# A change to a kernel

A Trainium2 kernel in raw Bass. Each change is traced through the code before it is run; then its result is given, and at the end why.

## The inputs

From the reference program:

~~~python
D_MODEL = 1024
BATCH = 1
SEQ = 1024
DEPTH = 1
N_MIXERS = 2
N_SB_LAYERS = (DEPTH + N_MIXERS - 1) // N_MIXERS
N_NSA_LAYERS = DEPTH // N_MIXERS
N_HEADS = 16
HEAD_DIM = 64
MIX_WIDTH = N_HEADS * HEAD_DIM
N_KV_HEADS = 4
GROUP = N_HEADS // N_KV_HEADS
SB_IN = 3 * MIX_WIDTH
NSA_IN = MIX_WIDTH + 6 * N_KV_HEADS * HEAD_DIM + 3 * N_HEADS
D_FF = ((8 * D_MODEL + 2) // 3 + 255) // 256 * 256
PLE_DIM = 256
Q_BLOCK = 128
REL_BUCKETS = 32
REL_MAX_DIST = 128
CMP_LEN = 32
CMP_STRIDE = 16
CMP_HIDDEN = 256
SEL_LEN = 64
SEL_TOPK = 16
WINDOW = 512
FORCED_SCORE = 100.0
EPS = 1e-6
_first_inputs = first_inputs
_narrow_inputs = first_inputs
EXPAND = 2
D_INNER = EXPAND * D_MODEL
D_CONV = D_INNER // 2
D_RET = D_INNER - D_CONV
RET_HEADS = 4
RET_QK_DIM = 256
RET_V_DIM = D_RET // RET_HEADS
CONV_WIDTH = 31
CHUNK = 128
ROPE_BASE = 10000.0
NORM_EPS = 1e-6
N_IN = 3 * D_CONV + 2 * RET_HEADS * RET_QK_DIM + 2 * D_RET
_first_inputs_2 = second_inputs
CHUNK_3 = 64
def setup_inputs(seed=0):
    out = dict(first_inputs(seed))
    for name, value in second_inputs(seed + 1).items():
        if name != "x":
            out[name + "_2"] = value
    for name, value in third_inputs(seed + 2).items():
        if name != "x":
            out[name + "_3"] = value
    return out
def setup_inputs(seed=0):
    import zlib
    import numpy as np
    out = dict(_drawn_inputs(seed))
    spreads = {}
    factors = {'conv_b_3': 2.71, 'ple_norm_w_3': 4.004}
    for name, (base, spread) in spreads.items():
        noise = np.random.default_rng([zlib.crc32(name.encode()), seed]).standard_normal(out[name].shape)
        drawn = base * np.exp(spread * noise) if base else spread * noise
        out[name] = __import__('jax').numpy.asarray(drawn.astype(out[name].dtype))
    for name, factor in factors.items():
        out[name] = (out[name] * factor).astype(out[name].dtype)
    return out
~~~

## The kernel

This version passes the check below. Parts that the changes do not touch are left out, as marked.

~~~python
from contextlib import ExitStack
import numpy as np
import concourse.bass as bass
from concourse import mybir
P = 128
D = 1024
KT = D // P
T = 1024
HALF = T // 2
F32 = mybir.dt.float32
F32R = mybir.dt.float32r
ACT = mybir.ActivationFunctionType
# ... lines 13 to 27 left out
S5_TAU, S5_H, S5_N = 8, 16, 64
S5_GROUPS = D // S5_H
S5_PAIRS = S5_GROUPS // 2
S5_BLOCKS = T // S5_TAU
S5_RUN = 16
S5_RUNS = S5_BLOCKS // S5_RUN
# ... lines 34 to 68 left out
def attention_order():
    unit_of, panel_of, freed, back, fills, n_panels = {}, {}, [], [], {}, 0
    def project(name):
# ... lines 72 to 80 left out
        back.extend({"out": [OUT_BACK] * 2, "half": [HALF_BACK]}.get(kind, [0] * dp))
# ... lines 82 to 114 left out
S5_OUT_AFTER = {n + 8: n for n in range(8)}
DT_TURN, DT_SOFT, DT_DECAY, DEC_SUM = 10, 12, 13, 15
S5_ADD_AFTER = {e + 1: n for e, n in S5_OUT_AFTER.items()}
# ... lines 118 to 159 left out
SUMS_OF = {_name: KT - ADDED_TILES.get(_name, 1) + 1 + (_n == 1) for _name, _n in NORMS}
# ... lines 161 to 195 left out
def build(nc, ins, out, last=None):
    run = [n for n, *_ in PHASES]
    if last:
        run = run[:run.index(last) + 1]
    n_panels = PANEL0[run[-1]] + TURNS[run[-1]] * PANELS[run[-1]]
    ctx = ExitStack()
    with ctx:
        sems = {}
        def S(name):
            if name not in sems:
                sems[name] = ctx.enter_context(nc.semaphore(name))
            return sems[name]
        def sb(name, shape, dt=F32, stack=ctx):
            return stack.enter_context(nc.sbuf_tensor(name, shape, dt))
        def dram(name, shape):
            return nc.dram_tensor(name, shape, F32, kind="Internal").ap()
# ... lines 212 to 234 left out
        s5p = sb("s5p", [P, 2, S5_TAU + 1, S5_PAIRS])
# ... lines 236 to 306 left out
        with ExitStack() as st:
            spill = sb("spill", [P, 2, T], F32, st)
            xc = sb("xc", [P, 2, T + 16], F32, st)
            s5t = sb("s5t", [P, 2, 4, S5_TAU, S5_H], F32, st)
            pb = sb("pb", [P, 2, 4, S5_TAU, S5_H], F32, st)
            w1 = sb("w1", [P, 2, 2, 4, P], F32, st)
            dt_rows = w1[0:SSD_HEADS, 0, :, :, :].rearrange("p c q n -> p (c q n)")
            w3 = sb("w3", [P, 2, 8, S5_TAU, S5_H], F32, st)
            s5q = sb("s5q", [P, 2, S5_PAIRS, S5_RUN], F32, st)
            gm = sb("gm", [P, 8, S5_H], F32, st)
            b0 = sb("b0", [P, 2, 4, S5_H], F32, st)
            bm = sb("bm", [P, 2, 4, S5_H], F32, st)
            bc = sb("bc", [P, KT, 4, 4, S5_H], F32, st)
            u5 = sb("u5", [P, S5_GROUPS, S5_BLOCKS], F32, st)
            dec = sb("dec", [P, 3, CHUNKS, SSD_HEADS], F32, st)
        s5 = h[:, :, :].rearrange("p k t -> p (k t)").rearrange("p (c q b) -> p c q b", c=2, q=S5_PAIRS)
        with ExitStack() as st:
            f = sb("f", [P, 2, 16, P], F32, st)
            zf = sb("zf", [P, 2, KT, P], F32, st)
            xt = sb("xt", [P, D], F32, st)
            bt = sb("bt", [P, SSD_GROUPS * P], F32, st)
            xd = sb("xd", [P, D], F32, st)
            xe = sb("xe", [P, D], F32, st)
# ... lines 330 to 333 left out
            state = sb("state", [P, D], F32, st)
            ys = sb("ys", [P, D], F32, st)
            dd = sb("dd", [P, KT, P], F32, st)
            gz = sb("gz", [P, D], F32, st)
            sq2 = sb("sq2", [P, D], F32, st)
# ... lines 339 to 351 left out
        y_spill = dram("y_spill", [D, S5_TAU, S5_BLOCKS])
# ... lines 353 to 408 left out
        def _(sp):
            for s in range(2):
                sp.dma_start(raw[:, s].rearrange("p k n -> p (k n)"), wstream[s]).then_inc(S(f"panel_in{s}"), 16)
            def stream(first, last):
                with sp.Fori(first // 2, last // 2) as i:
                    for s in range(2):
                        sp.wait_ge(S("panel_split"), i * 4 + (2 * s - 2))
                        sp.dma_start(raw[:, s].rearrange("p k n -> p (k n)"), wstream[i * 2 + s]).then_inc(
                            S(f"panel_in{s}"), 16)
            def stream_one(q):
                sp.wait_ge(S("panel_split"), split_count(q - 2, 1))
                sp.dma_start(raw[:, q % 2].rearrange("p k n -> p (k n)"), wstream[q]).then_inc(
                    S(f"panel_in{q % 2}"), 16)
            def stream_around(first, last):
                for p in SPLIT_TOGETHER:
                    if p + 4 <= last:
# ... lines 425 to 429 left out
                stream(first, last)
            if "s5_z" not in run:
                stream_around(2, n_panels)
            else:
                q0 = PANEL0["s5_u"] + 4
                stream_around(2, q0)
                sp.wait_ge(S("norm_low"), SPLIT0["second_final"] + 2 * KT)
                sp.dma_start(bc[:, :, :, :, :].rearrange("p n a q h -> p n (a q h)"),
                             ins["s5_bc"].rearrange("n p a q h -> p n (a q h)")).then_inc(S("bc_in"), 16)
                u_channels = spills[0:KT].rearrange("k p x -> (k p) x").rearrange(
                    "(g h) (t b) -> h g t b", h=S5_H, t=S5_TAU)
                q1 = PANEL0["xbc_first"] + 2
                for q in range(q0, q1 + 6):
                    if q == q1:
                        for m in range(2):
                            sp.wait_ge(S(f"spilled{m}"), 4 * 16)
                    for tau in {q1: [0], q1 + 1: [1, 2], q1 + 2: [3, 4], q1 + 3: [5, 6], q1 + 4: [7]}.get(q, []):
                        sp.dma_start(u5[tau * S5_H:(tau + 1) * S5_H, :, :], u_channels[:, :, tau, :]
                                     ).then_inc(S("u5_in"), 16)
                    stream_one(q)
                q2 = PANEL0["ssd_out"] + 2
                stream(q1 + 6, q2)
                for c in range(CHUNKS):
                    for m in range(2 if c == 0 else 0):
                        sp.wait_ge(S(f"spilled{m}"), 16 * 19)
                    if c >= 2:
                        sp.wait_ge(S("gz_ready"), c - 1)
                    t = slice(c * P, (c + 1) * P)
                    sp.dma_start(f[:, c % 2], spills[3 * KT:3 * KT + 16, :, t].rearrange("k p t -> p k t")
                                 ).then_inc(S(f"f_in{c % 2}"), 16)
                    for m in range(2 if c == 0 else 0):
# ... lines 461 to 466 stand in the diff
        def _(pool):
            nc.gpsimd.memset(eps[:, :], EPS).then_inc(S("eps"), 1)
            def split(panel, freed, back, gains=None, halves=range(2)):
                slot = panel.b % 2
                pool.wait_ge(S(f"panel_in{slot}"), panel.half(1) * 16)
                if gains is not None:
                    pool.wait_ge(S("setup"), 32)
                    nc.gpsimd.tensor_tensor(raw[:, slot], raw[:, slot],
                                            col(gains, 0, KT).unsqueeze(2).broadcast_to([P, KT, P]), ALU.mult
                                            ).then_inc(S("panel_weighed"), 1)
                if gains is not None:
                    pool.wait_ge(S("panel_weighed"), Count(panel.i, panel.c, panel.b - PANEL0["ssd_out"]).value(1))
                for part in halves:
                    k = slice(part * SLABS, (part + 1) * SLABS)
                    if freed is not None and part == 0:
# ... lines 482 to 504 left out
            for name in run:
# ... lines 506 to 508 left out
                if n > 1:
                    for i in range(1, n):
                        last = None if i == 1 else i - 1
                        turn(name, i, [(units(name, i) + (freed_after(name, last, dp - 2 + m) - UNITS[name]),
# ... lines 513 to 516 left out
        def _(pe):
# ... lines 518 to 578 left out
            def s5_kernel(n):
# ... lines 580 to 589 left out
                for p in range(4):
                    for par in range(2):
                        rows = slice(par * S5_N, (par + 1) * S5_N)
                        for c in range(2):
                            mm = nc.tensor.matmul(banks[6 + par][:, p * S5_H:(p + 1) * S5_H],
                                                  pb[rows, c, p, :, :], bm[rows, c, p, :], start=c == 0, stop=c == 1)
                mm.then_inc(S("gm_done"), 1)
            def s5_inputs(n):
                pe.wait_ge(S("w1_ready"), n + 1)
                pe.wait_ge(S("u5_in"), S5_TAU * 16)
                if n:
                    pe.wait_ge(S("s5_stored"), n)
                for p in range(4):
                    for c in range(2):
                        for par in range(2):
                            rows = slice(par * S5_N, (par + 1) * S5_N)
                            mm = nc.tensor.matmul(banks[4 + c][rows, p * P:(p + 1) * P], w1[:, n % 2, c, p, rows],
                                                  u5[:, 8 * n + 2 * p + par, :], start=True, stop=True,
                                                  skip_group_check=True)
                mm.then_inc(S("s5_in"), 1)
                pe.wait_ge(S("w3_in"), n * 128 + 128)
                pe.wait_ge(S("gm_ready"), min(n + 2, KT))
                if n:
                    pe.wait_ge(S("s5_local_added"), n)
                for q in range(8):
                    mm = nc.tensor.matmul(banks[6 + q // 4][:, q % 4 * P:(q % 4 + 1) * P], w3[:, n % 2, q, :, :],
                                          u5[:, 8 * n + q, :], start=True, stop=True)
                mm.then_inc(S("s5_local"), 1)
            def s5_outputs(n):
                pe.wait_ge(S("pc_ready"), n + 1)
# ... lines 620 to 626 stand in the diff
                        mm = nc.tensor.matmul(banks[4 + q % 2][:, q // 2 * P + 1:(q // 2 + 1) * P],
                                              pb[rows, c, q // 2, :, :], s5[rows, c, 4 * n + q // 2, 0:S5_BLOCKS - 1],
                                              start=c == 0, stop=c == 1, skip_group_check=True)
                mm.then_inc(S("s5_carried"), 1)
            def norm_sum_wide(name, k):
                last_added = ADDED_TILES[name] - 1
                if k == last_added:
                    pe.wait_ge(S("norm_added"), squares_added(name, k))
                    x = acc
                else:
                    pe.wait_ge(S("norm_square"), SQUARES0[name] + k + 1)
                    x = nb["sq"][:, k % 2, :]
                for th in range(2):
                    mm = nc.tensor.matmul(banks[NORM_BANK.get(name, 2) + th][:, :], M["ones"],
                                          x[:, th * HALF:(th + 1) * HALF], start=k == last_added, stop=k == KT - 1)
                    if th or k == KT - 1:
                        mm.then_inc(S("norm_summed"), 1)
            def norm_sum(name, k):
                last_added = ADDED_TILES.get(name, 1) - 1
# ... lines 646 to 666 left out
            def norm_spread(name, row, bank, sem):
                pe.wait_ge(S("norm_inv"), SECOND_NO[name] + 1)
                for c in range(CHUNKS):
                    mm = nc.tensor.matmul(banks[bank + c // 4][:, c % 4 * P:(c % 4 + 1) * P],
                                          rv[:, row, c:c + 1].broadcast_to([P, P]), M["ident"], start=True, stop=True)
# ... lines 672 to 951 left out
            if "s5_u" in run:
# ... lines 953 to 986 left out
                def within_xbc(e):
                    n = S5_OUT_AFTER.get(e - 2)
# ... lines 989 to 1021 left out
                    nc.tensor.matmul(banks[seg_banks[q]][:, :], M["after"],
                                     mt[:, 4 * q:4 * q + 4, :].rearrange("p h t -> p (h t)"),
                                     start=True, stop=True).then_inc(S("seg_done"), 1)
# ... lines 1025 to 1064 left out
                pe.wait_ge(S("state_ready"), c + 2)
                pe.wait_ge(S("ssd_square"), c + 1)
                for m in range(2):
                    mm = nc.tensor.matmul(banks[7][:, :], M["ones"],
                                          sq2[:, :].rearrange("p (g m t) -> p g m t", g=SSD_GROUPS, m=2)[:, :, m, :],
                                          start=m == 0, stop=m == 1)
                mm.then_inc(S("ssd_sum"), 1)
            def ssd_out_half(m, th):
                bank_free(units("ssd_out") + pair_unit(m, th))
                t = slice(th * HALF, (th + 1) * HALF)
                for k in range(KT):
                    mm = mm3(banks[m][:, :], wh[:, m, k, :], wl[:, m, k, :], xh[:, k, t], xl[:, k, t], k == 0, k == KT - 1)
                    if k == SLABS - 1:
                        mm.then_inc(S("unit_half"), 1)
                mm.then_inc(S("unit_done"), 1)
            if "ssd_out" in run:
# ... lines 1081 to 1086 stand in the diff
                ssd_direct(0)
                for c in range(CHUNKS):
                    ssd_inter(c)
                    if c:
                        ssd_sums(c - 1)
                    ssd_intra(c)
                    ssd_new(c)
                    if c + 1 < CHUNKS:
                        ssd_turn_x(c + 1)
                    ssd_turn_y(c)
                    if c + 1 < CHUNKS:
                        ssd_scores(c + 1)
                        ssd_decays(c + 1)
                        ssd_turn_b(c + 1)
                        ssd_direct(c + 1)
                split_done(panels("ssd_out") + 1, 1)
# ... lines 1103 to 1119 left out
        def _(act):
# ... lines 1121 to 1128 left out
            def norm_square(name, k, src=h):
# ... lines 1130 to 1133 left out
                added = ADDED_TILES.get(name, 0)
# ... lines 1135 to 1139 left out
            def norm_root(name):
                if NORMS_OF[name] == 1:
                    load_functions(EXP_AND_LN)
                    for th in range(2):
                        b = banks[NORM_BANK.get(name, 2) + th][:, :]
                        act.wait_ge(S("norm_summed"), SUMMED0[name] + SUMS_OF[name] - 1 + th)
                        A(b, b, ACT.Ln, bias=eps[:, 0:1], scale=1.0 / D).then_inc(S("norm_root"), 1)
# ... lines 1147 to 1151 left out
                A(rv[:, 0, :], banks[4][:, 0:CHUNKS], ACT.Sqrt, bias=eps[:, 0:1], scale=1.0 / D
                  ).then_inc(S("norm_root"), 1)
                if NORMS_OF[name] == 2:
                    act.wait_ge(S("norm_second"), sum(n == 2 and ROOT0[m] <= ROOT0[name] for m, n in NORMS))
                    A(rv[:, 3, :], rv[:, 2, :], ACT.Sqrt, bias=eps[:, 0:1], scale=1.0 / D
# ... lines 1157 to 1242 left out
            for g in range(STEPS):
# ... lines 1244 to 1252 left out
                if g % 4 == 3:
                    if j >= 2:
                        last = ("out", (j - 2) // 2, 15)
                        act.wait_ge(S("unit_done"), a_unit(last).value(1))
# ... lines 1257 to 1430 left out
            if "pw" in run:
# ... lines 1432 to 1456 left out
                last = turn_unit("pw", "out", 3)
                for k in range(KT):
                    for th in range(2):
                        evicted(act, last + (2 * k + th))
                    norm_square("second_final", k)
                norm_root("second_final")
            def spill_tile(unit, m, th, u, func, permuted):
# ... lines 1464 to 1466 left out
                if permuted:
                    q = S5_BLOCKS // 2
                    o = spill[:, m, :].rearrange("p (t b) -> p b t", t=S5_TAU)[:, th * q:(th + 1) * q, :]
                    b = b.rearrange("p (b t) -> p b t", t=S5_TAU)
# ... lines 1471 to 1497 left out
            if "s5_u" in run:
# ... lines 1499 to 1503 left out
                def s5_kernel(n):
                    act.wait_ge(S("gm_done"), n + 1)
                    if n:
                        act.wait_ge(S("w3_in"), n * 128)
                    for par in range(2):
                        mm = A(gm[:, :, :].rearrange("p (q a) h -> p a q h", a=2)[:, par],
                               banks[6 + par][:, 0:4 * S5_H].rearrange("p (q h) -> p q h", h=S5_H), ACT.Copy)
# ... lines 1511 to 1516 left out
                    for tau in range(S5_TAU):
                        rows = (tau + 1) * S5_H
                        act.dma_start(w3[0:rows, n % 2, :, tau, :], gm[P - rows:P]).then_inc(S("w3_in"), 16)
# ... lines 1520 to 1522 left out
                def s5_inputs(n):
# ... lines 1524 to 1529 left out
                    mm.then_inc(S("s5_stored"), 1)
                def y_store(n):
                    act.wait_ge(S("s5_added"), n + 1)
                    for tau in range(S5_TAU):
                        act.dma_start(y_channels[:, 8 * n:8 * n + 8, tau, :],
                                      u5[tau * S5_H:(tau + 1) * S5_H, 8 * n:8 * n + 8, :]).then_inc(S("y_stored"), 16)
                y_channels = y_spill.rearrange("(g h) t b -> h g t b", h=S5_H)
                def silu(e):
# ... lines 1538 to 1541 left out
                    if e in S5_ADD_AFTER and e < 15:
                        y_store(S5_ADD_AFTER[e])
# ... lines 1544 to 1593 left out
                    take_xbc(e)
                    if e == DT_SOFT:
                        softplus()
                for m in range(2):
                    unit = units("z_last") + 2 * m
                    for th in range(2):
                        produced(act, unit + th)
                        A(z_tiles[m][:, th * HALF:(th + 1) * HALF], banks[th][:, :], ACT.Silu
                          ).then_inc(S(f"bank_free{th}"), 1)
                        if m == 0 and th == 0:
                            silu(15)
                    for th in range(2):
                        evicted(act, unit + th)
                    act.wait_ge(S(f"spilled{m}"), 16 * 19)
                    act.dma_start(spills[KT + 14 + m], z_tiles[m][:, :]).then_inc(S(f"spilled{m}"), 16)
                    if m == 0:
# ... lines 1610 to 1616 stand in the diff
                  ).then_inc(S("dec_ready"), 1)
            def ssd_take_x(c):
                act.wait_ge(S("x_turned"), c + 1)
                if c:
                    act.wait_ge(S("xd_ready"), c)
                for q in range(2):
                    mm = A(xt[:, q * 512:(q + 1) * 512], banks[q][:, :], ACT.Copy)
# ... lines 1624 to 1630 stand in the diff
                    act.wait_ge(S("seg_done"), 4 * c + q + 1)
                    A(lt[:, 4 * q:4 * q + 4, :], banks[seg_banks[q]][:, :].rearrange("p (h t) -> p h t", t=P),
                      ACT.Exp).then_inc(S("lt_ready"), 1)
            def ssd_take_b(c):
                act.wait_ge(S("b_turned"), c + 1)
                if c:
                    act.wait_ge(S("new_done"), c)
                A(bt[:, :], banks[6][:, :], ACT.Copy).then_inc(S("bt_ready"), 1)
            def ssd_square(c):
                act.wait_ge(S("gz_ready"), c + 1)
                if c:
                    act.wait_ge(S("ssd_sum"), c)
                A(sq2[:, :], gz[:, :], ACT.Square).then_inc(S("ssd_square"), 1)
            def ssd_root(c):
                act.wait_ge(S("ssd_sum"), c + 1)
                A(banks[7][:, :], banks[7][:, :], ACT.Ln, bias=eps[:, 0:1], scale=SSD_GROUPS / D
# ... lines 1647 to 1657 left out
                act.dma_start(h[:, :, :], h_spill[:, :, :]).then_inc(S("h_moved"), 16)
                ssd_take_b(0)
                for part in range(2):
                    ssd_steps(1, part)
                for c in range(CHUNKS):
                    if c + 1 < CHUNKS:
                        ssd_take_x(c + 1)
                        ssd_exp(c + 1)
                        ssd_take_b(c + 1)
                    ssd_square(c)
                    if c + 2 < CHUNKS:
                        ssd_steps(c + 2, 0)
                    ssd_root(c)
                    if c + 2 < CHUNKS:
                        ssd_steps(c + 2, 1)
                    ssd_high(c)
# ... lines 1674 to 1679 stand in the diff
                    y5_load(k)
                for k in range(KT):
                    act.wait_ge(S(f"y5_in{k % 2}"), k // 2 * 16 + 16)
                    if k >= 2:
                        act.wait_ge(S("yg_low"), k - 1)
                    A(yg[:, k % 2, :].rearrange("p (b t) -> p b t", t=S5_TAU),
                      y5[:, k % 2, :].rearrange("p (t b) -> p b t", t=S5_TAU), ACT.Gelu_apprx_tanh
                      ).then_inc(S("yg_ready"), 1)
                    act.wait_ge(S("yg_ready"), k + 1)
                    if k + 2 < KT:
                        y5_load(k + 2)
                    A(y5h[:, k, :], yg[:, k % 2, :], ACT.Copy).then_inc(S("yg_high"), 1)
                act.wait_ge(S("yg_low"), KT)
                all_evicted(act, "ssd_out")
                for i in range(4):
# ... lines 1695 to 1716 left out
                last = turn_unit("glu", "out", 3)
                for k in range(KT):
                    for th in range(2):
                        evicted(act, last + (2 * k + th))
# ... lines 1721 to 1729 left out
        def _(dve):
            V = nc.vector
            steps_done = 0
            def link(ins):
                nonlocal steps_done
                steps_done += 1
                ins.then_inc(S("vector_step"), 1)
                dve.wait_ge(S("vector_step"), steps_done)
            def norm_add(name, k):
# ... lines 1739 to 1741 left out
                if k:
                    dve.wait_ge(S("norm_added"), squares_added(name, k - 1))
                    V.tensor_tensor(acc[:, :], acc[:, :], nb["sq"][:, k % 2, :], ALU.add
                                    ).then_inc(S("norm_added"), 1)
                if NORMS_OF[name] == 2:
                    weight = gs[:, second_no[name], 1, k:k + 1]
                    if k:
                        mm = V.scalar_tensor_tensor(acc2[:, :], nb["sq"][:, k % 2, :], weight, acc2[:, :], ALU.mult,
                                                    ALU.add)
# ... lines 1751 to 1763 left out
            def norm_split(name, gain, mode="split", src=h, taken={}):
                hn, n0 = nb["hn"], SPLIT0[name]
                spread = 2 * INV0[name]
                def scale(i):
# ... lines 1768 to 1772 left out
                    V.scalar_tensor_tensor(hn[:, i % 4, :], src[:, k, th * HALF:(th + 1) * HALF], gain(k),
                                           banks[NORM_BANK.get(name, 2) + th][:, :], ALU.mult, ALU.mult
                                           ).then_inc(S("norm_scaled"), 1)
                def low(i):
# ... lines 1777 to 1779 left out
                    if mode == "mod":
                        mm = V.scalar_tensor_tensor(xl[:, k, t], hn[:, i % 4, :], mod[:, k:k + 1],
                                                    xh[:, k, t].bitcast(F32), ALU.add, ALU.subtract)
# ... lines 1783 to 1806 left out
            def add_tiles(unit, gates=None, half_way=None, norm=None, then=None):
                for n in range(KT):
                    if n == KT // 2 and half_way is not None:
                        half_way()
                    for th in range(2):
                        t = slice(th * HALF, (th + 1) * HALF)
                        produced(dve, unit + (2 * n + th))
                        if gates is None:
                            V.tensor_tensor(h[:, n, t], banks[th][:, :], h[:, n, t], ALU.add
                                            ).then_inc(S(f"bank_free{th}"), 1)
                        else:
                            V.scalar_tensor_tensor(h[:, n, t], banks[th][:, :], gates(n), h[:, n, t],
                                                   ALU.mult, ALU.add).then_inc(S(f"bank_free{th}"), 1)
# ... lines 1820 to 1829 left out
            def attn_take(key):
# ... lines 1831 to 1838 left out
                elif kind in ("out", "half"):
                    n, t = u // 2, slice(u % 2 * HALF, (u % 2 + 1) * HALF)
                    produced(dve, a_unit(key))
                    V.tensor_tensor(h[:, n, t], banks[u % 2][:, :], h[:, n, t], ALU.add
                                    ).then_inc(S(f"bank_free{u % 2}"), 1)
            norm_split("mix", gain("norm_mix"), taken={PAIR_TAKEN[1]: lambda: attn_take(("k", 0, 0))})
            TT = V.tensor_tensor
            def complex_product(link, out, x, y, tmp, conj=False, last=None):
                link(TT(tmp[0], x[0], y[0], ALU.mult))
                link(TT(tmp[1], x[1], y[1], ALU.mult))
                link(TT(out[0], tmp[0], tmp[1], ALU.subtract))
                link(TT(tmp[0], x[0], y[1], ALU.mult))
                link(TT(tmp[1], x[1], y[0], ALU.mult))
                if conj:
                    V.scalar_tensor_tensor(out[1], tmp[0], -1.0, tmp[1], ALU.mult, ALU.subtract).then_inc(last, 1)
                else:
                    link(TT(out[1], tmp[0], tmp[1], ALU.add))
            def s5_coefficients():
                k = [s5c[:, j, :] for j in range(12)]
                dve.wait_ge(S("s5_act"), 1)
                link(TT(k[4], k[0], k[3], ALU.mult))
                link(TT(k[6], k[1], k[3], ALU.mult))
                link(V.tensor_scalar(k[9], k[6], 1.0 / TURN, ROUND, ALU.mult, ALU.add))
                link(V.tensor_scalar(k[9], k[9], ROUND, None, ALU.subtract))
                for part in TURN_PARTS:
                    link(V.scalar_tensor_tensor(k[6], k[9], -part, k[6], ALU.mult, ALU.add))
# ... lines 1865 to 1868 left out
                link(TT(k[8], k[8], k[8], ALU.mult))
                link(V.tensor_scalar(k[8], k[8], -2.0, 1.0, ALU.mult, ALU.add))
# ... lines 1871 to 1873 left out
                link(TT(pr[:, 1, :], k[5], k[8], ALU.mult))
                link(TT(pi[:, 1, :], k[5], k[7], ALU.mult))
                for j in range(2, S5_TAU + 1):
                    complex_product(link, (pr[:, j, :], pi[:, j, :]), (pr[:, j - 1, :], pi[:, j - 1, :]),
                                    (pr[:, 1, :], pi[:, 1, :]), (k[9], k[10]))
                link(TT(k[9], k[0], k[0], ALU.mult))
                link(TT(k[10], k[1], k[1], ALU.mult))
                link(TT(k[9], k[9], k[10], ALU.add))
                link(V.reciprocal(k[11], k[9]))
                link(V.tensor_scalar(k[3], pr[:, 1, :], -1.0, None, ALU.add))
                link(TT(k[4], k[3], k[0], ALU.mult))
                link(TT(k[5], pi[:, 1, :], k[1], ALU.mult))
                link(TT(k[4], k[4], k[5], ALU.add))
                link(TT(k[5], pi[:, 1, :], k[0], ALU.mult))
                link(TT(k[6], k[3], k[1], ALU.mult))
                link(TT(k[5], k[5], k[6], ALU.subtract))
                link(TT(k[0], k[4], k[11], ALU.mult))
                link(TT(k[1], k[5], k[11], ALU.mult))
# ... lines 1892 to 1924 left out
            if "ffn_first" in run:
# ... lines 1926 to 1950 left out
                def mod_products(n):
                    dve.wait_ge(S("mod_in"), n * 16 + 16)
                    for k in range(KT):
# ... lines 1954 to 1956 left out
                        else:
                            dve.wait_ge(S("mod_step"), n * 9 + k)
                            mm = V.scalar_tensor_tensor(msum[:, :], rawm[:, k, :], c_, msum[:, :], ALU.mult, ALU.add)
                        mm.then_inc(S("mod_step"), 1)
                def mod_add(n):
# ... lines 1962 to 1967 left out
                    V.tensor_tensor(m_, banks[6][:, 0:2], b_, ALU.add).then_inc(S("mod_step"), 1)
# ... lines 1969 to 1985 left out
            def gate_add(name, g, norm):
                for m in range(2 * KT):
# ... lines 1988 to 1992 left out
                    V.tensor_tensor(h[:, m // 2, t], h[:, m // 2, t], sg[:, m % 2, :], ALU.add
# ... lines 1994 to 2004 left out
            if "conv" in run:
                dve.wait_ge(S("mod_step"), 9 * MOD_BATCHES)
                V.scalar_tensor_tensor(modg[:, :], mod[:, 8:16], 1.0, col("norm_g_2", 0, 8), ALU.add, ALU.mult
# ... lines 2008 to 2029 left out
            def conv_tap(n, k, acc, out):
                for th in range(2):
# ... lines 2032 to 2034 left out
                    if k == 0:
# ... lines 2036 to 2038 left out
                        V.tensor_scalar(o, a_in, w, col("conv_b_2", n), ALU.mult, ALU.add).then_inc(S("conv_step"), 1)
                        continue
                    dve.wait_ge(S("conv_step"), n * CONV_STEPS + (2 * k - 1 + th))
                    if k < CONV_TAPS - 1:
                        V.scalar_tensor_tensor(o, a_in, w, o, ALU.mult, ALU.add).then_inc(S("conv_step"), 1)
                    else:
                        if 2 <= n < KT - 1:
                            dve.wait_ge(S(f"conv_stored{n % 2}"), n // 2 * 16)
                        V.scalar_tensor_tensor(out(th), a_in, w, o, ALU.mult, ALU.add).then_inc(S("conv_done"), 1)
            def last_taps(many):
                nonlocal taps_done
                last = lambda th: last_acc[:, th * HALF:(th + 1) * HALF]
                for k in range(taps_done, min(taps_done + many, CONV_TAPS)):
                    conv_tap(KT - 1, k, last, last)
# ... lines 2053 to 2060 left out
            def conv_total(n):
# ... lines 2062 to 2065 left out
                if n == 0:
                    V.tensor_tensor(acc[:, :], cv[:, tiles[0], :], cv[:, tiles[1], :], ALU.add
# ... lines 2068 to 2070 left out
                V.tensor_tensor(acc[:, :], acc[:, :], cv[:, tiles[n + 1], :], ALU.add).then_inc(S("mean_acc"), 1)
            def retention(n):
                dve.wait_ge(S("tabs_in"), n * 16 + 16)
                for x, dst in enumerate((qr, kr)):
# ... lines 2075 to 2083 left out
                    for th in range(2):
# ... lines 2085 to 2096 left out
                        V.tensor_tensor(dst[:, 1, t], dst[:, 1, t], rt[:, 1, :], ALU.add
# ... lines 2098 to 2110 left out
                for th in range(2):
                    dve.wait_ge(S("ret_sum"), n * 2 + (th + 1))
                    for m in range(2):
                        o = ot[:, m, th * HALF:(th + 1) * HALF]
                        V.scalar_tensor_tensor(o, banks[2 + th][:, :], -1.0 / RET_DIM, o, ALU.mult, ALU.add
                                               ).then_inc(S("o_centered"), 1)
                dve.wait_ge(S("rg_in"), n * 16 + 16)
                for th in range(2):
# ... lines 2119 to 2123 left out
                    for m in range(2):
                        dve.wait_ge(S("r_scaled"), n * 4 + (2 * th + m + 1))
                        V.scalar_tensor_tensor(ot[:, m, t], ot[:, m, t], col("ret_gn_b_2", 2 * n + m), rg[:, m, t],
                                               ALU.add, ALU.mult).then_inc(S("ry_done"), 1)
# ... lines 2128 to 2137 left out
            if "pw" in run:
                for k in range(KT):
                    for th in range(2):
# ... lines 2141 to 2143 left out
                        V.scalar_tensor_tensor(c_, banks[2 + th][:, :], -1.0 / D, c_, ALU.mult, ALU.add
# ... lines 2145 to 2187 left out
            if "s5_u" in run:
# ... lines 2189 to 2195 left out
                small5 = [t[:, 0:4 * S5_H].rearrange("p (q h) -> p q h", q=4) for t in flat5]
                def powers(n, first):
                    r = []
                    for c in range(2):
                        q = s5p[:, c, first:first + S5_TAU, 4 * n:4 * n + 4]
                        q = q if first else q[:, ::-1]
                        r.append(q.rearrange("p a q -> p q a").unsqueeze(3).broadcast_to([P, 4, S5_TAU, S5_H]))
                    return r
                def over_tau(t):
                    return [x.unsqueeze(2).broadcast_to([P, 4, S5_TAU, S5_H]) for x in t]
                def s5_kernel(n):
                    if n:
                        dve.wait_ge(S("gm_done"), n)
                    q = [s5c[:, c, 4 * n:4 * n + 4].unsqueeze(2).broadcast_to([P, 4, S5_H]) for c in range(2)]
                    complex_product(link, (b0[:, 0], b0[:, 1]), q, (bc[:, n, 0], bc[:, n, 1]), small5)
                    link(V.tensor_copy(bm[:, 0], bc[:, n, 2]))
                    complex_product(link, (pb[:, 0], pb[:, 1]), over_tau([b0[:, 0], b0[:, 1]]), powers(n, 0), tmp5)
                    V.tensor_scalar(bm[:, 1], bc[:, n, 3], -1.0, None, ALU.mult).then_inc(S("pb_ready"), 1)
                def s5_local(n):
                    dve.wait_ge(S("s5_local"), n + 1)
                    for q in range(8):
                        d_ = col("s5_D_3", 8 * n + q)
                        mm = V.scalar_tensor_tensor(u5[:, 8 * n + q, :], u5[:, 8 * n + q, :], d_,
                                                    banks[6 + q // 4][:, q % 4 * P:(q % 4 + 1) * P], ALU.mult, ALU.add)
                    mm.then_inc(S("s5_local_added"), 1)
# ... lines 2221 to 2226 stand in the diff
                    dve.wait_ge(S("s5_carried"), n + 1)
                    for par in range(2):
                        y = u5[:, 8 * n + par:8 * n + 8:2, 1:]
                        mm = TT(y, y, banks[4 + par][:, :].rearrange("p (g b) -> p g b", b=P)[:, :, 1:], ALU.add)
# ... lines 2231 to 2237 stand in the diff
                    link(TT(t1, a[0], old, ALU.mult))
# ... lines 2239 to 2245 stand in the diff
                    advance(runs[:, :, :, :, j], runs[:, :, :, :, j - 1], a, shape)
# ... lines 2247 to 2253 stand in the diff
                    last_ = [s5q[:, c, :, m - 1:m].broadcast_to([P, S5_PAIRS, m]) for c in range(2)]
                    tmp = [t[:, 0:S5_PAIRS * m].rearrange("p (q j) -> p q j", j=m) for t in flat5]
                    complex_product(link, [s5q[:, c, :, m:2 * m] for c in range(2)],
                                    [s5q[:, c, :, 0:m] for c in range(2)], last_, tmp)
                    m *= 2
                dve.wait_ge(S("bc_in"), 16)
                s5_kernel(0)
                def xbc_taps(e):
                    m = e % 2
                    dve.wait_ge(S("x_first"), e + 1)
                    for k in range(1, SSD_TAPS):
                        w = col("conv_w_3", e * SSD_TAPS + k)
                        o, a_in = spill[:, m, :], xc[:, m, k:k + T]
                        if k > 1:
                            dve.wait_ge(S("x_step"), 2 * e + k - 1)
                        V.scalar_tensor_tensor(o, a_in, w, o, ALU.mult, ALU.add).then_inc(
                            S("x_step" if k < SSD_TAPS - 1 else "xo_ready"), 1)
                def step_widths():
                    dve.wait_ge(S("dt_step"), 6)
                    V.scalar_tensor_tensor(dt[:, :, :], dt[:, :, :], 0.0, dtmp[:, :, :], ALU.max, ALU.add
                                           ).then_inc(S("dt_step"), 1)
                    dve.wait_ge(S("dt_step"), 7)
                    V.scalar_tensor_tensor(da[:, :, :], dt[:, :, :], -1.0,
                                           expA[:, :].unsqueeze(1).broadcast_to([P, CHUNKS, SSD_HEADS]), ALU.mult,
                                           ALU.mult).then_inc(S("da_ready"), 1)
                dve.wait_ge(S("zeroed"), 3)
                for e in range(XBC_FIRST):
                    xbc_taps(e)
                for n in range(KT):
                    if n + 1 < KT:
                        s5_kernel(n + 1)
# ... lines 2285 to 2290 stand in the diff
                    within_run(j)
                for g in range(1, 4):
                    next_run(g)
                for e in range(XBC_FIRST, 16):
                    xbc_taps(e)
                    if e < XBC_FIRST + 2:
                        for g in range(2):
# ... lines 2298 to 2304 stand in the diff
                        V.tensor_tensor(dt[:, :, :], banks[2][:, 0:P].rearrange("p (c h) -> p c h", h=SSD_HEADS),
                                        col("dt_bias_3", 0, 16).unsqueeze(1).broadcast_to([P, CHUNKS, SSD_HEADS]), ALU.add
                                        ).then_inc(S("dt_step"), 1)
                    if e == DT_DECAY:
                        step_widths()
                s5_add(7)
            def heads(t, q):
                return t[:, q * 512:(q + 1) * 512].rearrange("p (h d) -> p h d", d=SSD_P)
            def per_head(t, q):
                return t[:, 8 * q:8 * q + 8].unsqueeze(2).broadcast_to([P, 8, SSD_P])
            def ssd_weigh_x(c):
                dve.wait_ge(S("xt_ready"), c + 1)
                if c:
                    dve.wait_ge(S("intra_done"), c)
                else:
# ... lines 2320 to 2333 left out
            def ssd_mask(c):
                dve.wait_ge(S("bc_done"), c + 1)
                V.tensor_tensor(sm[:, :, :], banks[4][:, :].rearrange("p (g t) -> p g t", t=P),
                                M["upto"].unsqueeze(1).broadcast_to([P, SSD_GROUPS, P]), ALU.mult
                                ).then_inc(S("sm_ready"), 1)
            def ssd_weights(c):
# ... lines 2340 to 2342 left out
                V.tensor_tensor(l4, l4, sm[:, :, :].unsqueeze(2).broadcast_to([P, SSD_GROUPS, 4, P]), ALU.mult
                                ).then_inc(S("w_masked"), 1)
            def ssd_output(c):
# ... lines 2346 to 2353 left out
                for q in range(2):
                    y = ys[:, q * 512:(q + 1) * 512]
                    mm = V.tensor_tensor(y, y, banks[2 + q][:, :], ALU.add)
                mm.then_inc(S("ys_ready"), 1)
            def ssd_state(c):
# ... lines 2359 to 2362 left out
                for q in range(2):
                    y = state[:, q * 512:(q + 1) * 512]
                    mm = V.tensor_tensor(y, y, banks[6 + q][:, :], ALU.add)
# ... lines 2366 to 2370 left out
                dve.wait_ge(S(f"z_in{c % 2}"), (c // 2 + 1) * 16)
                if c:
                    dve.wait_ge(S("ssd_low"), c)
                for q in range(2):
                    mm = V.tensor_tensor(gz[:, q * 512:(q + 1) * 512], zf[:, c % 2, 4 * q:4 * q + 4, :].rearrange(
                        "p k t -> p (k t)"), banks[2 + q][:, :], ALU.mult)
                mm.then_inc(S("gz_ready"), 1)
            def ssd_scale(c):
                dve.wait_ge(S("rs_ready"), c + 1)
                V.tensor_tensor(gz4, gz4, banks[7][:, :].rearrange("p (g t) -> p g t", t=P).unsqueeze(2).broadcast_to(
                    [P, SSD_GROUPS, 2, P]), ALU.mult).then_inc(S("gn_ready"), 1)
            def ssd_low(c):
                t = slice(c * P, (c + 1) * P)
                dve.wait_ge(S("ssd_high"), c + 1)
                V.tensor_tensor(xl[:, :, t], gz8, xh[:, :, t].bitcast(F32), ALU.subtract).then_inc(S("ssd_low"), 1)
            if "ssd_out" in run:
# ... lines 2387 to 2393 stand in the diff
                                ).then_inc(S("dd_ready"), 1)
                dve.wait_ge(S("state_ready"), 1)
                ssd_weights(0)
                for c in range(CHUNKS):
                    ssd_output(c)
                    ssd_state(c)
                    if c:
                        ssd_low(c - 1)
                    if c + 1 < CHUNKS:
                        ssd_weigh_x(c + 1)
                    ssd_gate(c)
                    if c + 1 < CHUNKS:
                        ssd_mask(c + 1)
                        ssd_weights(c + 1)
                        ssd_decay_x(c + 1)
                    ssd_scale(c)
                ssd_low(CHUNKS - 1)
            if "glu" in run:
                dve.wait_ge(S("h_moved"), 32)
                for k in range(KT):
                    for u in (2 * k, 2 * k + 1):
# ... lines 2415 to 2417 left out
                        TT(h[:, m, t], banks[u % 2][:, :], h[:, m, t], ALU.add).then_inc(S(f"bank_free{u % 2}"), 1)
                    dve.wait_ge(S("yg_high"), k + 1)
                    TT(y5l[:, k, :], yg[:, k % 2, :], y5h[:, k, :].bitcast(F32), ALU.subtract
                       ).then_inc(S("yg_low"), 1)
                def glu_low(i, m):
                    for th in range(2):
                        t, y = slice(th * HALF, (th + 1) * HALF), 2 * (i % 2) + m
                        dve.wait_ge(S("vh_ready"), 4 * i + 2 * m + th + 1)
                        TT(vl[:, y, t], vt5[:, th, :], vh[:, y, t].bitcast(F32), ALU.subtract
                           ).then_inc(S("vl_ready"), 1)
                for kind, i in TURN_ORDER:
# ... lines 2429 to 2435 left out
                    for m in range(2):
                        for th in range(2):
# ... lines 2438 to 2441 left out
                            link(TT(v, y5h[:, 2 * i + m, t].bitcast(F32), y5l[:, 2 * i + m, t].bitcast(F32), ALU.add))
                            evicted(dve, unit + (2 * m + th))
                            link(TT(v, v, sig5[:, th, :], ALU.mult))
                            TT(v, v, z5[:, m, t], ALU.mult).then_inc(S("v_ready"), 1)
# ... lines 2446 to 2456 left out
def lay_out(a):
    def tiles(w):
        k, n = w.shape
        return w.reshape(k // P, P, n // P, P).transpose(2, 1, 0, 3)
    def slabs(w):
        k, n = w.shape
# ... lines 2463 to 2466 left out
    def out_pairs(w):
        s = slabs(w)
        return [pack([s[2 * c + t, n] for n in range(KT) for t in range(2)]) for c in range(s.shape[0] // 2)]
# ... lines 2470 to 2502 left out
    wide = list(tiles(w3[:, :5 * D]))
    wdt = np.zeros((D, 2 * P), np.float32)
    wdt[:, P:P + SSD_HEADS] = w3[:, 5 * D:]
    stream += wide[:KT] + wide[3 * KT:3 * KT + XBC_FIRST] + wide[KT:3 * KT - 2] + list(tiles(wdt))
    stream += wide[3 * KT + XBC_FIRST:] + wide[3 * KT - 2:3 * KT]
    stream += list(tiles(a["w_out_3"][0][D:]))
    glu, o3 = tiles(a["s5_w_glu_3"]  [0]), out_pairs(a["w_out_3"][0][:D])
# ... lines 2510 to 2515 left out
    for name, (c, n) in COLS.items():
        w = np.asarray(a[name])
        if name in ("conv_w_2", "conv_w_3"):
            w = w[0].reshape(w.shape[1], n // w.shape[1], P).transpose(2, 1, 0)
            cols[:, c:c + n] = w.reshape(P, n)
        elif name == "s5_D_3":
            cols[:, c:c + n] = np.tile(w.reshape(S5_GROUPS, S5_H).T, (S5_TAU, 1))
        elif name == "ssd_D_3":
            cols[:, c:c + n] = np.repeat(w.reshape(-1), SSD_P).reshape(n, P).T
        elif name in ("dt_bias_3", "A_log_3"):
            cols[:, c:c + n] = np.broadcast_to(w.reshape(1, n), (P, n))
# ... lines 2527 to 2531 left out
    def feature_major(x):
        return np.ascontiguousarray(x.T.reshape(-1, P, x.shape[0]).transpose(1, 0, 2))
    maps = {"wstream": stream, "mod_w": mod_w, "cols": cols, "mats": mats, "x": feature_major(a["x"][0]),
            "p1": feature_major(a["p"][0, 0]), "p3": feature_major(a["p_3"][0, 0])}
    def pairs(x):
        x = x.reshape((S5_PAIRS, 2, S5_N) + x.shape[2:])
        return np.moveaxis(x, 0, 2).reshape((P, S5_PAIRS) + x.shape[3:])
    dt = np.broadcast_to(a["s5_log_dt_3"][0][:, None], (S5_GROUPS, S5_N))
# ... lines 2540 to 2542 left out
    maps["s5_bc"] = bc.reshape(P, 4, KT, 4, S5_H).transpose(2, 0, 1, 3, 4)
# ... lines 2544 to 2557 left out
def kernel(**inputs):
# ... lines 2559 to 2562 left out
    for name, a in lay_out({k: np.asarray(v) for k, v in inputs.items()}).items():
        a = np.ascontiguousarray(a)
        arrays[f"in_{name}"] = a
        args[name] = nc.dram_tensor(f"in_{name}", a.shape, mybir.dt.from_np(a.dtype), kind="ExternalInput").ap()
# ... lines 2567 to 2570 left out
    return np.ascontiguousarray(y.transpose(2, 1, 0)).reshape(1, T, D)
~~~

## The check

Each version is built for the chip and then run in the instruction-level simulator with its race detector on. The run must end, and the outputs must be finite and agree with the reference within bounds. A version can fail by a data race, a semaphore race, a deadlock, NaN or inf, wrong values, a read of memory that it has not written, or a refusal by the build. The simulator fills memory that was never written with NaN and refuses most reads of bytes that still belong to an earlier tile. The race detector takes semaphore waits and drains, with what follows from them, as order. Queue order serves between TensorE's matmuls and transposes, except in the row-tile case below; on another engine it does not order a compute instruction's write after an earlier compute instruction's read, whatever the distance. It also counts as data races, when nothing orders them, two engines on one PSUM bank and 32-partition quadrant, reads included; two matmuls from different row tiles of one tiling mode into one bank and quadrant; and two Pool instructions in which different Q7 cores both read or both write the same 16 partitions, the cores being counted from each operand's start partition. A wait on an engine's compute instruction covers its earlier compute instructions. Most reads of SBUF or PSUM bytes last written under another tensor's name are refused, padding included.

## Change 1, to the kernel above

~~~diff
--- before.py
+++ after.py
@@ -461,6 +461,11 @@
                         sp.wait_ge(S(f"spilled{m}"), 16 * 20)
                     sp.dma_start(zf[:, c % 2], spills[2 * KT:3 * KT, :, t].rearrange("k p t -> p k t")
                                  ).then_inc(S(f"z_in{c % 2}"), 16)
+                    if c == 1:
+                        sp.wait_ge(S("s5_added"), KT)
+                        for tau in range(S5_TAU):
+                            sp.dma_start(y_spill.rearrange("(g h) t b -> h g t b", h=S5_H)[:, D // S5_H - 8:, tau, :],
+                                         u5[tau * S5_H:(tau + 1) * S5_H, D // S5_H - 8:, :]).then_inc(S("y_last"), 16)
                 stream(q2, n_panels)
             sp.wait_ge(S("stored"), 128)
         @block.gpsimd
@@ -620,7 +625,7 @@
                 if n:
                     pe.wait_ge(S("s5_added"), n)
                 else:
-                    pe.wait_ge(S("s5_stored"), KT)
+                    pe.wait_ge(S("s5_scanned"), 1)
                 for q in range(8):
                     rows = slice(q % 2 * S5_N, (q % 2 + 1) * S5_N)
                     for c in range(2):
@@ -1081,6 +1086,7 @@
                 all_evicted(pe, "z_last")
                 pe.wait_ge(S("dec_ready"), 1)
                 ssd_turn_x(0)
+                pe.wait_ge(S("s5_added"), KT)
                 ssd_scores(0)
                 ssd_decays(0)
                 ssd_turn_b(0)
@@ -1610,7 +1616,7 @@
                         act.wait_ge(S("pc_ready"), KT)
                         for part in range(2):
                             ssd_steps(0, part)
-                    y_store(6 + m)
+                        y_store(6)
                 load_functions(EXP_AND_LN)
                 act.wait_ge(S("dec_sum"), 1)
                 A(dec[:, :, :, :].rearrange("p r c h -> p (r c h)"), banks[3][:, 0:3 * P], ACT.Exp
@@ -1624,7 +1630,7 @@
                 mm.then_inc(S("xt_ready"), 1)
             def ssd_exp(c):
                 if c == 0:
-                    act.wait_ge(S("y_stored"), KT * S5_TAU * 16)
+                    act.wait_ge(S("y_stored"), (KT - 1) * S5_TAU * 16)
                 else:
                     act.wait_ge(S("intra_done"), c)
                 for q in range(4):
@@ -1674,6 +1680,8 @@
             if "glu" in run:
                 act.wait_ge(S("ssd_low"), CHUNKS)
                 def y5_load(k):
+                    if k == KT - 1:
+                        act.wait_ge(S("y_last"), S5_TAU * 16)
                     act.dma_start(y5[:, k % 2, :], y_spill.rearrange("(k p) t b -> k p (t b)", p=P)[k]
                                   ).then_inc(S(f"y5_in{k % 2}"), 16)
                 for k in range(2):
@@ -2221,6 +2229,8 @@
                 def s5_product(n):
                     if n:
                         dve.wait_ge(S("s5_carried"), n)
+                    else:
+                        dve.wait_ge(S("gm_done"), KT)
                     complex_product(link, (pb[:, 0], pb[:, 1]), over_tau([bc[:, n, 2], bc[:, n, 3]]), powers(n, 1),
                                     tmp5, conj=True, last=S("pc_ready"))
                 def s5_add(n):
@@ -2231,7 +2241,7 @@
                     mm.then_inc(S("s5_added"), 1)
                 runs = s5.rearrange("p c q (g j) -> p c q g j", j=S5_RUN)
                 powers_a = scan_a[:, :].rearrange("p (c q j) -> p c q j", c=2, q=S5_PAIRS)
-                def advance(new, old, a, shape):
+                def advance(new, old, a, shape, last=False):
                     size = 2 * S5_PAIRS * shape[-1]
                     t1, t2 = [t[:, 0:size].rearrange("p (c q n) -> p c q n", c=2, q=S5_PAIRS)
                               for t in (scan_t1, scan_t2)]
@@ -2239,7 +2249,11 @@
                     link(TT(t2, a[1], old, ALU.mult))
                     link(TT(new, new, t1, ALU.add))
                     link(TT(new[:, 0], new[:, 0], t2[:, 1], ALU.subtract))
-                    link(TT(new[:, 1], new[:, 1], t2[:, 0], ALU.add))
+                    mm = TT(new[:, 1], new[:, 1], t2[:, 0], ALU.add)
+                    if last:
+                        mm.then_inc(S("s5_scanned"), 1)
+                    else:
+                        link(mm)
                 def within_run(j):
                     shape = [P, 2, S5_PAIRS, S5_RUNS]
                     a = [powers_a[:, c, :, 0:1].unsqueeze(1).broadcast_to(shape) for c in range(2)]
@@ -2247,7 +2261,8 @@
                 def next_run(g):
                     shape = [P, 2, S5_PAIRS, S5_RUN]
                     a = [powers_a[:, c].unsqueeze(1).broadcast_to(shape) for c in range(2)]
-                    advance(runs[:, :, :, g, :], runs[:, :, :, g - 1, S5_RUN - 1:S5_RUN].broadcast_to(shape), a, shape)
+                    advance(runs[:, :, :, g, :], runs[:, :, :, g - 1, S5_RUN - 1:S5_RUN].broadcast_to(shape), a, shape,
+                            g == S5_RUNS - 1)
                 link(V.tensor_copy(s5q[:, :, :, 0], s5p[:, :, S5_TAU, :]))
                 m = 1
                 while m < S5_RUN:
@@ -2285,6 +2300,7 @@
                     if n:
                         s5_local(n - 1)
                 s5_local(KT - 1)
+                s5_product(0)
                 dve.wait_ge(S("s5_stored"), KT)
                 link(V.tensor_copy(powers_a, s5q[:, :, :, :]))
                 for j in range(1, S5_RUN):
@@ -2298,7 +2314,7 @@
                             next_run(4 + 2 * (e - XBC_FIRST) + g)
                     if e in S5_ADD_AFTER:
                         s5_add(S5_ADD_AFTER[e])
-                    if e in S5_OUT_AFTER:
+                    if S5_OUT_AFTER.get(e):
                         s5_product(S5_OUT_AFTER[e])
                     if e == DT_TURN:
                         dve.wait_ge(S("dt_step"), 1)
@@ -2387,7 +2403,7 @@
                 ssd_weigh_x(0)
                 ssd_decay_x(0)
                 ssd_mask(0)
-                dve.wait_ge(S("y_stored"), KT * S5_TAU * 16)
+                dve.wait_ge(S("y_stored"), (KT - 1) * S5_TAU * 16)
                 V.memset(state[:, :], 0.0).then_inc(S("state_ready"), 1)
                 V.tensor_tensor(dd[:, :, :], M["ident"].unsqueeze(1).broadcast_to([P, KT, P]),
                                 col("ssd_D_3", 0, KT).unsqueeze(2).broadcast_to([P, KT, P]), ALU.mult
~~~

### Trace

1. The hunks, in order.
 - SP, at c == 1: waits `s5_added` KT, then eight DMAs store u5 groups 56..63 to y_spill, incrementing `y_last`.
 - PE `s5_outputs(0)`: the wait on `s5_stored` KT becomes `s5_scanned` 1.
 - PE ssd_out: a wait on `s5_added` KT after `ssd_turn_x(0)`, before `ssd_scores(0)`.
 - ACT: `y_store(6 + m)` becomes `y_store(6)` inside `m == 0`.
 - ACT `ssd_exp(0)`: the `y_stored` threshold falls to (KT-1)*8*16.
 - ACT `y5_load(7)`: waits `y_last` 128.
 - DVE `s5_product(0)`: waits `gm_done` KT. It moves before the scan, and the loop skips n = 0.
 - DVE `advance`: with `last`, the final op increments `s5_scanned` and is not linked. `next_run` passes `g == S5_RUNS - 1`.
 - DVE: the `y_stored` wait before the state memset is lowered too.

2. Store counts. `S5_ADD_AFTER` is {9:0, ..., 16:7}. ACT's `e < 15` covers e = 9..14, so y_store(0..5) run there. y_store(6) follows in z_last, once, because it sits in `if m == 0` and outside the `part` loop. The total is 7*8*16 = 896, and both lowered waits ask for exactly 896. `y_last` gets 8*16 = 128 and its one wait asks for 128. No partial DMA count is used as a meaning. Counts close.

3. The new DMA's shapes. D // S5_H - 8 = 56. The source is u5[16 rows, 56:64, 128]; the destination is h=16, g=8, b=128. Partitions come from dim 0 and both memories are legal for a DMA. Tile 7 is written by `s5_local(7)`, which includes column 0, and by `s5_add(7)` on columns 1..127. Both precede `s5_added` = 8 on DVE, and SP waits for 8. The first read is ordered.

4. Can SP's wait block? Before it, SP has issued f and z for chunks 0 and 1 and all panels up to q2 = PANEL0["ssd_out"] + 2. `s5_add(7)` needs `s5_carried` 8, from PE work in or before z_last, whose panels are already issued. Chunk 2's loads come after, and nothing in `s5_add(7)` needs them. No cycle.

5. Does anything overwrite u5 tile 7 while `y_last` is in flight? In floats per partition the first stack is spill 2048, xc 2080, s5t 1024, pb 1024, w1 2048, w3 2048, s5q 1024, gm, b0 and bm 384, bc 2048. Hence u5 starts at 13728 if the allocator stacks in order. Tile 7 is 20896..21920 and dec starts at 21920.
 The second stack has f 4096, zf 2048, xt 1024, bt 512 (four groups), xd and xe 2048: 9728. After the left-out lines 330 to 333 come state, ys, dd, gz and sq2: 5120. The sum is 14848 plus the hidden part. Two 16-head matrices (mt, lt) are 4096 and sm is 512, giving 19456 if they are the hidden part. That leaves 1440 below tile 7. The estimate clears, though lines 330 to 333 and 339 to 351 are not printed and could add a buffer.

6. The glu buffers meet the same question, since only y5_load(7) waits `y_last`. y5 and yg are 2048 each, and y5h and y5l 8192 each: 20480, below 20896 if they are stacked first. Their declarations are left out. No printed line places one of them on tile 7.

7. Tile 6 and earlier can be overwritten by state, ys and the rest. DVE waits 896 before the memset, and ACT waits 896 before its first `lt` write. Those stores have landed, and every buffer below 20896 is guarded as before.

8. PSUM banks. `s5_add(7)` reads banks 4 and 5. Formerly ACT's y_store(7) waited `s5_added` 8 ahead of `dec_ready`, so PE inherited that order. Now PE waits it directly before `ssd_scores(0)`, whose result is banks[4]. `ssd_turn_x(0)` precedes the wait, and its result is read by `ssd_take_x` from banks 0 and 1. No bank conflict with DVE there.

9. Does ACT lose order by skipping y_store(7)? `ssd_take_x(0)` writes xt at 6144..7168, over the pb tail and w1. It waits `x_turned`, a PE instruction later than `s5_outputs(7)`, and a wait covers earlier PE instructions. zf writes over s5t and pb are gated by `spilled` 20, which never depended on y_store(7). Closed by `act.wait_ge(S("x_turned"), c + 1)`.

10. `s5_scanned`. S5_RUNS = 128/16 = 8. The loop does g = 1..3, then e = XBC_FIRST gives 4 and 5, and e = XBC_FIRST + 1 gives 6 and 7. Only g = 7 is last, so there is one increment. `within_run` leaves `last` False. DVE waited `s5_stored` KT before scanning, so PE inherits ACT's release of banks 4 and 5. The increment also covers new[:, 0] and every earlier run. s5 is complete for PE.

11. The unlinked last scan op reads scan_t2. Is there a later unsynchronised write to it? The following `xbc_taps` write spill. The next `tmp5` write is `s5_product(1)`, which waits `s5_carried` 1; PE raised that after `s5_scanned` 1. Link counting is unaffected, since `steps_done` does not advance either.

12. The early `s5_product(0)` writes pb. Its last reader is the gm matmul of n = 7, and `gm_done` KT closes that. Earlier `tmp5` uses are linked. `pc_ready` may now precede the scan, but PE also waits `s5_scanned`. For n = 1 and later the order add, product, carried is as before, and pc_ready still reaches 8.

13. Does the scan destroy pb, or does its first copy race with the product's final read of `tmp5`? The final op is unlinked: it increments only `pc_ready`. The copy into powers_a waits only earlier links and `s5_stored`. It would race if scan_a shares tmp5's storage, and pb would be lost if a scan buffer lies in pb. A scan temporary on tmp5 alone is safe, because the linked copy covers the product. scan_a, scan_t1 and scan_t2 each need 1024 floats. w1 and w3 hold 2048 each and are idle after `s5_local` KT, so three disjoint areas exist. The definitions are left out, so this is neither closed nor shown to fail.

14. Weighing. Counts, DMA order, bank release and the scan handshake close on printed lines. The riskiest new access is the early write of pb and tmp5 next to the scan. Its PE side is closed by `dve.wait_ge(S("gm_done"), KT)`; its overlap with the scan buffers rests on left-out lines. The second risk is placement over u5 tile 7, where the estimates clear. No printed line shows a fault, so a pass is forecast, with a race or wrong values from aliasing as the remaining chance.

Verdict before the run: it passes the check (chance of passing: 66 in 100).

### Result

The version passed the check. It also gave the right result on a Trainium2 chip.

## Why change 1 passed

A near version failed with a data race:

~~~text
PsumBankConflict: PSUM bank conflict (core 0): PE WRITE(bank4) and the earlier DVE READ(bank4) both use PSUM bank 4, partitions 0-31, and nothing orders them: the earlier instruction is DVE instruction #2438 and engine PE is only synchronized with DVE instructions through #2437.
Prior Instruction I-26524 : DVE TensorTensor wait:S[s5_carried]>=8 out=[dt.float32@u5_set+7169:[[8192, 128], [256, 4], [1, 127]]] in=[dt.float32@u5_set+7169:[[8192, 128], [256, 4], [1, 127]], dt.float32@bank4_set+1:[[512, 128], [128, 4], [1, 127]]] op=AluOpType.add 
[cut]
~~~

From that version to this one:

~~~diff
--- before.py
+++ after.py
@@ -1087,4 +1087,5 @@
                 pe.wait_ge(S("dec_ready"), 1)
                 ssd_turn_x(0)
+                pe.wait_ge(S("s5_added"), KT)
                 ssd_scores(0)
                 ssd_decays(0)
~~~

The change takes tile 7's store away from ACT and gives it to SP. The weak place is PSUM banks 4 and 5. `s5_add(7)` on DVE reads `banks[4 + par]`, and `ssd_scores(0)` on PE then writes bank 4. Before the change, ACT's `y_store(7)` waited `s5_added` for 8 before the activation that raises `dec_ready`, so PE's wait on `dec_ready` also ordered it after that read. With only `y_store(6)` left, ACT waits for 7, and that inherited order ends one add short.

`pe.wait_ge(S("s5_added"), KT)`, placed before `ssd_scores(0)`, restores it. The increment sits on the second add, so it covers the bank 4 add before it.

The near version lacks exactly this line. Its message names a PE write of bank 4 against a DVE add that waited `s5_carried` >= 8 and reads bank 4 from offset 1, which is the par 0 add of `s5_add(7)`. PE was synchronized one DVE instruction short of it. The rule comes from the message and from the PSUM page of the Trainium skill: two engines on one bank and quadrant need an order between them, reads included.

The trace in hindsight. The forecast was right. Step 8 decided it: it found that `y_store(7)` had carried the order to PE and that the new wait replaces it before bank 4 is written. One premise in step 13 is not sound: it calls all of w1 idle after `s5_local` KT, but `dt_rows = w1[0:SSD_HEADS, 0, :, :, :]` is a view of slot 0 of w1, and the lines that use it are left out. Slot 1 of w1 (1024 floats) and w3 (2048) still give three disjoint areas of 1024, so the step's conclusion does not change. The counts 896 and 128, the tile 7 range 20896 to 21920 and the single `s5_scanned` increment all hold. Steps 5 and 6 rested on left-out declarations and assumed stacking; step 13 rested on the unseen places of scan_a, scan_t1, scan_t2 and tmp5. The pass settles that the checker found no unordered overlap there.

To carry over. When a store and its wait move off an engine, list the engines that got their order through that engine's later semaphores, and check that each next write to the PSUM bank still follows the last read of it.
